# Router logits computed transposed in two column tiles and folded back by a matmul, with the low-part normalisation and the first gather reordered

A Trainium2 kernel in raw Bass, reviewed for correctness before it was run.

## The reference

~~~python
import jax, jax.numpy as jnp
from jax import lax
import numpy as np
D_MODEL = 1024
BATCH = 1
SEQ = 512
DEPTH = 1
CHUNK = 64
GMLP_BLOCK = 128
GMLP_GROUPS = 8
GMLP_WIDTH = D_MODEL
GMLP_GROUP_WIDTH = GMLP_WIDTH // GMLP_GROUPS
HEAD_DIM = 64
N_HEADS = D_MODEL // HEAD_DIM
N_KV_HEADS = 4
WINDOW = 128
WINDOW_CHUNKS = WINDOW // CHUNK
ATTN_WIDTH = N_HEADS * HEAD_DIM
KV_WIDTH = N_KV_HEADS * HEAD_DIM
IN_SPLITS = (GMLP_WIDTH, GMLP_WIDTH, ATTN_WIDTH, KV_WIDTH, KV_WIDTH, D_MODEL, D_MODEL)
IN_WIDTH = sum(IN_SPLITS)
N_GROUPS = 4
EXPERTS_PER_GROUP = 8
N_EXPERTS = N_GROUPS * EXPERTS_PER_GROUP
TOP_K = 2
D_EXPERT = D_MODEL // 2
EPS = 1e-6
NEG_INF = -1e30
kernel_name = "hybrid_gmlp_swa_hmoe_block"
def rmsnorm(x, g):
    xf = x.astype(jnp.float32)
    r = lax.rsqrt(jnp.mean(xf * xf, axis=-1, keepdims=True) + EPS)
    return (xf * r).astype(x.dtype) * g
def layernorm(x, g, b):
    xf = x.astype(jnp.float32)
    mu = jnp.mean(xf, axis=-1, keepdims=True)
    var = jnp.mean(jnp.square(xf - mu), axis=-1, keepdims=True)
    return ((xf - mu) * lax.rsqrt(var + EPS)).astype(x.dtype) * g + b
def alibi_slopes(n_heads):
    return np.power(2.0, -8.0 * (np.arange(n_heads) + 1) / n_heads).astype(np.float32)
def gmlp_spatial_gating(u, v, ln_g, ln_b, w_s, b_s):
    B, S, _ = v.shape
    nb = S // GMLP_BLOCK
    vn = layernorm(v, ln_g, ln_b).reshape(B, nb, GMLP_BLOCK, GMLP_GROUPS, GMLP_GROUP_WIDTH)
    pos_chunk = np.arange(GMLP_BLOCK) // CHUNK
    mask = pos_chunk[None, :] <= pos_chunk[:, None]
    w = jnp.where(mask[None], w_s, jnp.zeros_like(w_s))
    sv = jnp.einsum('gij,bnjgc->bnigc', w, vn) + b_s.T[None, None, :, :, None]
    return u * sv.reshape(B, S, GMLP_WIDTH)
def sliding_window_attention(q, k, v, sinks):
    B, S = q.shape[:2]
    nc = S // CHUNK
    rep = N_HEADS // N_KV_HEADS
    band = WINDOW_CHUNKS * CHUNK
    qb = q.reshape(B, nc, CHUNK, N_KV_HEADS, rep, HEAD_DIM)
    pad = ((0, 0), ((WINDOW_CHUNKS - 1) * CHUNK, 0), (0, 0), (0, 0))
    kc = jnp.pad(k, pad).reshape(B, nc + WINDOW_CHUNKS - 1, CHUNK, N_KV_HEADS, HEAD_DIM)
    vc = jnp.pad(v, pad).reshape(B, nc + WINDOW_CHUNKS - 1, CHUNK, N_KV_HEADS, HEAD_DIM)
    kband = jnp.concatenate([kc[:, w:w + nc] for w in range(WINDOW_CHUNKS)], axis=2)
    vband = jnp.concatenate([vc[:, w:w + nc] for w in range(WINDOW_CHUNKS)], axis=2)
    scores = jnp.einsum('bnqkrd,bnskd->bnkrqs', qb, kband,
                        preferred_element_type=jnp.float32) * (HEAD_DIM ** -0.5)
    qpos = (WINDOW_CHUNKS - 1) * CHUNK + np.arange(CHUNK)
    kpos = np.arange(band)
    dist = np.abs(qpos[:, None] - kpos[None, :]).astype(np.float32)
    alibi = -alibi_slopes(N_HEADS).reshape(N_KV_HEADS, rep, 1, 1) * dist
    valid = (np.arange(nc)[:, None] + kpos[None, :] // CHUNK - (WINDOW_CHUNKS - 1)) >= 0
    scores = jnp.where(valid[None, :, None, None, None, :], scores + alibi, NEG_INF)
    sink = sinks.astype(jnp.float32).reshape(1, 1, N_KV_HEADS, rep, 1, 1)
    m = jnp.maximum(jnp.max(scores, axis=-1, keepdims=True), sink)
    p = jnp.exp(scores - m)
    denom = jnp.sum(p, axis=-1, keepdims=True) + jnp.exp(sink - m)
    probs = (p / denom).astype(v.dtype)
    out = jnp.einsum('bnkrqs,bnskd->bnqkrd', probs, vband)
    return out.reshape(B, S, ATTN_WIDTH)
def hierarchical_moe(x, w_rg, b_rg, w_re, b_re, w_gate, w_up, w_down):
    B, S, D = x.shape
    n = B * S
    xf = x.reshape(n, D)
    glog = (xf @ w_rg + b_rg).astype(jnp.float32)
    gprob = jax.nn.softmax(glog, axis=-1)
    gsel = jnp.argmax(glog, axis=-1)
    pg = jnp.take_along_axis(gprob, gsel[:, None], axis=-1)
    elog_all = (xf @ w_re + b_re).astype(jnp.float32).reshape(n, N_GROUPS, EXPERTS_PER_GROUP)
    elog = jnp.take_along_axis(elog_all, gsel[:, None, None], axis=1)[:, 0]
    topv, topi = lax.top_k(elog, TOP_K)
    tw = jax.nn.softmax(topv, axis=-1) * pg
    eid = gsel[:, None] * EXPERTS_PER_GROUP + topi
    combine = jnp.sum(jax.nn.one_hot(eid, N_EXPERTS, dtype=jnp.float32) * tw[..., None], axis=1)
    combine = combine.astype(x.dtype)
    y = jnp.zeros_like(xf)
    for e in range(N_EXPERTS):
        h = jax.nn.silu(xf @ w_gate[e]) * (xf @ w_up[e])
        y = y + combine[:, e:e + 1] * (h @ w_down[e])
    return y.reshape(B, S, D)
def setup_inputs(seed: int = 0) -> dict:
    key = jax.random.key(seed)
    ks = jax.random.split(key, 24)
    f32 = jnp.float32
    L = DEPTH
    def nrm(k, shape, scale):
        return jax.random.normal(k, shape, f32) * scale
    return {
        "x": nrm(ks[0], (BATCH, SEQ, D_MODEL), 1.0),
        "norm_mix_g": 1.0 + nrm(ks[1], (L, D_MODEL), 0.02),
        "w_in": nrm(ks[2], (L, D_MODEL, IN_WIDTH), D_MODEL ** -0.5),
        "gate_bias": nrm(ks[3], (L, 2 * D_MODEL), 0.1),
        "gmlp_ln_g": 1.0 + nrm(ks[4], (L, GMLP_WIDTH), 0.02),
        "gmlp_ln_b": nrm(ks[5], (L, GMLP_WIDTH), 0.02),
        "gmlp_w_s": nrm(ks[6], (L, GMLP_GROUPS, GMLP_BLOCK, GMLP_BLOCK), 0.5 * GMLP_BLOCK ** -0.5),
        "gmlp_b_s": 1.0 + nrm(ks[7], (L, GMLP_GROUPS, GMLP_BLOCK), 0.1),
        "attn_sinks": nrm(ks[8], (L, N_HEADS), 0.5),
        "w_branch_a": nrm(ks[9], (L, GMLP_WIDTH, D_MODEL), GMLP_WIDTH ** -0.5),
        "w_branch_b": nrm(ks[10], (L, ATTN_WIDTH, D_MODEL), ATTN_WIDTH ** -0.5),
        "w_out": nrm(ks[11], (L, D_MODEL, D_MODEL), D_MODEL ** -0.5),
        "norm_ffn_g": 1.0 + nrm(ks[12], (L, D_MODEL), 0.02),
        "w_router_group": nrm(ks[13], (L, D_MODEL, N_GROUPS), D_MODEL ** -0.5),
        "b_router_group": nrm(ks[14], (L, N_GROUPS), 0.01),
        "w_router_expert": nrm(ks[15], (L, D_MODEL, N_EXPERTS), D_MODEL ** -0.5),
        "b_router_expert": nrm(ks[16], (L, N_EXPERTS), 0.01),
        "w_gate": nrm(ks[17], (L, N_EXPERTS, D_MODEL, D_EXPERT), D_MODEL ** -0.5),
        "w_up": nrm(ks[18], (L, N_EXPERTS, D_MODEL, D_EXPERT), D_MODEL ** -0.5),
        "w_down": nrm(ks[19], (L, N_EXPERTS, D_EXPERT, D_MODEL), D_EXPERT ** -0.5),
        "norm_final_g": 1.0 + nrm(ks[20], (D_MODEL,), 0.02),
    }
def reference(x, norm_mix_g, w_in, gate_bias, gmlp_ln_g, gmlp_ln_b, gmlp_w_s, gmlp_b_s,
              attn_sinks, w_branch_a, w_branch_b, w_out, norm_ffn_g, w_router_group,
              b_router_group, w_router_expert, b_router_expert, w_gate, w_up, w_down,
              norm_final_g):
    B, S, _ = x.shape
    split_idx = [int(i) for i in np.cumsum(IN_SPLITS)[:-1]]
    h = x
    for l in range(DEPTH):
        xn = rmsnorm(h, norm_mix_g[l])
        proj = xn @ w_in[l]
        zu, zv, q, k, va, ga, gb = jnp.split(proj, split_idx, axis=-1)
        u = jax.nn.gelu(zu, approximate=False)
        v = jax.nn.gelu(zv, approximate=False)
        y_a = gmlp_spatial_gating(u, v, gmlp_ln_g[l], gmlp_ln_b[l], gmlp_w_s[l], gmlp_b_s[l]) @ w_branch_a[l]
        att = sliding_window_attention(q.reshape(B, S, N_HEADS, HEAD_DIM),
                                       k.reshape(B, S, N_KV_HEADS, HEAD_DIM),
                                       va.reshape(B, S, N_KV_HEADS, HEAD_DIM),
                                       attn_sinks[l])
        y_b = att @ w_branch_b[l]
        gates = jax.nn.sigmoid(jnp.concatenate([ga, gb], axis=-1) + gate_bias[l])
        g_a, g_b = jnp.split(gates, 2, axis=-1)
        h = h + (g_a * y_a + g_b * y_b) @ w_out[l]
        hn = rmsnorm(h, norm_ffn_g[l])
        h = h + hierarchical_moe(hn, w_router_group[l], b_router_group[l], w_router_expert[l],
                                 b_router_expert[l], w_gate[l], w_up[l], w_down[l])
    return rmsnorm(h, norm_final_g)
_drawn_inputs = setup_inputs
def setup_inputs(seed=0):
    import zlib
    import numpy as np
    out = dict(_drawn_inputs(seed))
    spreads = {}
    factors = {'gmlp_ln_g': 3.913,
     'gmlp_ln_b': 4.912,
     'attn_sinks': 3.509,
     'b_router_group': 4.166,
     'b_router_expert': 3.314,
     'norm_final_g': 2.95}
    for name, (base, spread) in spreads.items():
        noise = np.random.default_rng([zlib.crc32(name.encode()), seed]).standard_normal(out[name].shape)
        drawn = base * np.exp(spread * noise) if base else spread * noise
        out[name] = __import__('jax').numpy.asarray(drawn.astype(out[name].dtype))
    for name, factor in factors.items():
        out[name] = (out[name] * factor).astype(out[name].dtype)
    return out
~~~

## The kernel before

This version passed the check below.

Parts that the change does not touch are left out, as marked.

~~~python
from collections import namedtuple
from contextlib import ExitStack
import numpy as np
import concourse.bass as bass
from concourse import mybir
F32 = mybir.dt.float32
F32R = mybir.dt.float32r
BF16 = mybir.dt.bfloat16
I32 = mybir.dt.int32
ALU = mybir.AluOpType
ACT = mybir.ActivationFunctionType
AX = mybir.AxisListType
P = 128
EPS = 1e-6
MASKED = -1e30
SPACED = 512.0
KB = 1024
def build_block(nc, x, norm_mix_g, w_in, gate_bias, gmlp_ln_g, gmlp_ln_b, gmlp_w_s, gmlp_b_s,
                attn_sinks, w_branch_a, w_branch_b, w_out, norm_ffn_g, w_router_group,
                b_router_group, w_router_expert, b_router_expert, w_gate, w_up, w_down,
                norm_final_g, out):
    _, SEQ, D = x.shape
    TT = SEQ // P
    KT = D // P
    GROUPS = gmlp_w_s.shape[1]
    H = attn_sinks.shape[1]
    KVW = (w_in.shape[2] - 5 * D) // 2
    HD = D // H
    KVH = KVW // HD
    REP = H // KVH
    CHUNKS = SEQ // HD
    NG = w_router_group.shape[2]
    NE = w_router_expert.shape[2]
    EPG = NE // NG
    DE = w_gate.shape[3]
    FT = DE // P
    ROWS = 64
    OV_PAIRS = -(-((2 * SEQ - NE) // ROWS) // 2)
    OV_TILES = 2 * OV_PAIRS
    MAX_OV = SEQ // ROWS - 1
    NR = NG + NE
    SCALE = float(HD) ** -0.5
    slopes = [float(np.float32(2.0 ** (-8.0 * (h + 1) / H))) for h in range(H)]
    FIXED = 4
    SORTED = NE - FIXED
    LIGHT = 12
    LIGHT_ROWS = ROWS // 2
    HEAVY = SORTED - LIGHT
    RUNS = LIGHT // 4
    HEAVY_RUN = HEAVY // (RUNS - 1)
    RUN = 1 + HEAVY_RUN // 2
    ITERS = FIXED // 2 + HEAVY // 2 + RUNS
    LAST = ITERS - 1
    GATHERS = -(-ITERS // 2)
    OV_ROW = GATHERS * 2 * P
    OVER_AT = FIXED // 2 + 1
    QUAD_ROUNDS = [FIXED // 2 + RUN * b for b in range(RUNS)]
    PLACE_ROW = [P + RUN * P * (p // HEAVY_RUN) + ROWS * (p % HEAVY_RUN) for p in range(HEAVY)]
    PLACE_ROW += [RUN * P * (p // 4) + LIGHT_ROWS * (p % 4) for p in range(LIGHT)]
    ROW_JUMPS = [(p, PLACE_ROW[p] - PLACE_ROW[p - 1] - (ROWS if p <= HEAVY else LIGHT_ROWS)) for p in range(1, SORTED)]
# ... lines 61 to 98 left out
    vec_rows = at("vec_rows", [5 * KT, P], F32, 214)
    ident = at("ident", [P, P], F32, 218)
    small = at("small", [P, 220], F32, 218.5)
    R = [at(f"R{u}", [P, 8 * DE], F32, kb) for u, kb in enumerate((0, 32, 48, 64, 16, 80, 144, 160))]
    first_gate = at("first_gate", [P, 8 * DE], F32, 8)
    gate_rest = at("gate_rest", [P, 2 * DE], F32, 200)
    first_down = [at(f"first_down{half}", [P, 4 * DE], F32, kb) for half, kb in enumerate((24, 136))]
    hn_hi = at("hn_hi", [P, TT, KT, P], F32R, 96)
    hn_lo = at("hn_lo", [P, TT, KT, P], F32R, 112)
    hg = at("hg", [P, TT, KT, P], F32, 128)
    hgT = [at(f"hgT{j}", [P, KT, 2 * P], F32, 144 + 8 * j) for j in range(2)]
    packT = at("packT", [P, KT, 2 * P], F32, 128)
    y_hi = at("y_hi", [P, D], F32R, 136)
    y_lo = at("y_lo", [P, D], F32R, 140)
    h_tok = at("h_tok", [P, TT, D], F32, 176)
    ffn_g = at("ffn_g", [P, D], F32, 192)
    w_router = at("w_router", [P, KT, NR], F32, 196)
    squares = at("squares", [P, 512], F32, 216)
    logits = at("logits", [P, TT, NR], F32, 198)
    b_router = at("b_router", [P, NR], F32, 198.5625)
    onehot = at("onehot", [P, TT, 2 * P], F32R, 192)
    onehotT = [at(f"onehotT{b}", [P, SEQ], F32R, kb) for b, kb in enumerate((196, 206))]
    silu_g = at("silu_g", [P, DE], F32, 200)
    actT = at("actT", [P, FT, P], F32, 200)
    act_rows = at("act_rows", [P, FT, P], F32, 202)
    sort_cmp = at("sort_cmp", [P, SORTED, SORTED], F32, 192)
    order_cmp = at("order_cmp", [1, SORTED, SORTED], F32, 192)
    weight_b = at("weight_b", [P, 2 * P], F32, 205)
    row_iota = at("row_iota", [P, 2 * P], F32, 213)
    weight_a = at("weight_a", [P, TT, 2 * P], F32, 214)
    final_g = at("final_g", [P, D], F32, 208)
    result = at("result", [P, TT, D], F32, 32)
    square_of = at("square_of", [P, 8, 512], F32, 0)
    taken = [0]
# ... lines 133 to 146 left out
    def temp(name, shape, dt=F32):
# ... lines 148 to 150 left out
        return at(name, shape, dt, room[0] - n)
    em, rank, beyond = (temp(f"route{i}", [P, TT, NE]) for i in range(3))
    sel, cand = (temp(f"route_p{i}", [P, 2, TT, NE]) for i in range(2))
    picked = at("picked", [P, TT, NE], BF16, 205)
# ... lines 155 to 173 left out
    with ctx:
        bank = [ctx.enter_context(nc.psum_tensor(f"bank{i}", [P, 512], F32)) for i in range(8)]
        def sem(name):
            return ctx.enter_context(nc.semaphore(name))
        WIDE, TALL = 4, 8
# ... lines 179 to 220 left out
        ZV, Q, KVA, ZU, GA, GB, WO = 0, 4, 8, 10, 14, 22, 30
        UNITS = len(units)
# ... lines 223 to 238 left out
        wsT_psum, wsT_ready, ln_ready = sem("wsT_psum"), sem("wsT_ready"), sem("ln_ready")
        va_psum, va_ready, kT_cleared = sem("va_psum"), sem("va_ready"), sem("kT_cleared")
        sv_done, sp_ready = sem("sv_done"), sem("sp_ready")
        alibi_ready, scores_done, scores_read, negmax_ready = (
            sem(n) for n in ("alibi_ready", "scores_done", "scores_read", "negmax_ready"))
        exp_done, probs_ready, turned, probsT_ready = (
            sem(n) for n in ("exp_done", "probs_ready", "turned", "probsT_ready"))
        pv_done, att_ready, merged_ready, h_ready = (
            sem(n) for n in ("pv_done", "att_ready", "merged_ready", "h_ready"))
        dve_step = sem("dve_step")
        hsq_summed, hg_ready, hgT_psum, hgT_a, hgT_b, rstd_ready = (
            sem(n) for n in ("hsq_summed", "hg_ready", "hgT_psum", "hgT_a", "hgT_b", "rstd_ready"))
        hn_hi_ready, hn_lo_ready = sem("hn_hi_ready"), sem("hn_lo_ready")
        router_scaled, logits_done, hgT_c = sem("router_scaled"), sem("logits_done"), sem("hgT_c")
        logits_ready = sem("logits_ready")
        route_sub, route_exp, picked_ready, choices_spread, ranks_done, routed = (
            sem(n) for n in ("route_sub", "route_exp", "picked_ready", "choices_spread", "ranks_done", "routed"))
        slot_loaded = [sem(f"slot_loaded{s}") for s in range(4)]
        over_slot_loaded = [sem(f"over_slot_loaded{s}") for s in range(4)]
        over_pair_free = sem("over_pair_free")
        Line = namedtuple("Line", "row_step onehot_ready pack_done pack_a pack_b gate_done up_done silu_ready rows_ready "
                          "rows_turned actT_ready y_left down_done y_hi_ready y_lo_ready weights_turned "
                          "row_weight_ready onehotT_ready spread_done h_added")
        main = Line(*(sem(name) for name in Line._fields))
        over = Line(*(sem("over_" + name) for name in Line._fields))
        ysq_summed, y_gained, out_stored = sem("ysq_summed"), sem("y_gained"), sem("out_stored")
        final_g_psum, final_g_ready = sem("final_g_psum"), sem("final_g_ready")
        y_mean_ready, y_root_ready = sem("y_mean_ready"), sem("y_root_ready")
        y_rstd_ready, last_spread = sem("y_rstd_ready"), sem("last_spread")
        result_low, result_high = sem("result_low"), sem("result_high")
        ranks_read, first_onehot, first_weights = sem("ranks_read"), sem("first_onehot"), sem("first_weights")
# ... lines 270 to 289 left out
        PACK_BANKS = (2, 3, 7, 4)
        SPREAD_BANKS = ((2, 3, 5, 6), (7, 0, 1, 2))
        FINAL = ((0, 0, 2), (0, 1, 3), (0, 2, 0), (0, 3, 1), (1, 0, 7), (1, 1, 4), (1, 2, 5), (1, 3, 6))
# ... lines 293 to 296 left out
        STEPS_DONE = len(steps)
        LAST_STEPS = (STEPS_DONE - 2, STEPS_DONE - 1)
        LAST_PARTS = ((0, 2, 0, 2), (2, 4, 0, 1), (2, 3, 1, 2), (3, 4, 1, 2))
        assert STEPS_DONE % 4 == 0
        PARTED = {0: 48, 4: 48, 5: 64, 6: 64, 7: 64, 10: 64}
# ... lines 302 to 306 left out
        STEPS = 2 * CHUNKS
# ... lines 308 to 311 left out
        def _(sp):
# ... lines 313 to 318 left out
            def flat(w, e):
                return w[0, e].rearrange("(p c) n -> p (c n)", p=P)
            def load_half(k, s, w, e, half):
                part = slice(half * 4 * DE, (half + 1) * 4 * DE)
                sp.dma_start(R[2 * (k % 4) + s][:, part].rearrange("p (a n) -> p a n", a=1),
                             w[0, bass.ds(e, 1), :, :].rearrange("a (p c) n -> p a (c n)", p=P)[:, :, part]
# ... lines 325 to 342 left out
            for c in range(2, UNITS - 2):
                load_unit(c)
                if c == GB + 3:
                    sp.wait_ge(att_ready, STEPS)
                    sp.dma_start(h_tok[:, :, :], x[0].rearrange("(t p) d -> p t d", p=P)).then_inc(x_reloaded, 16)
                    for dst, src in ((ffn_g[:, :], norm_ffn_g[0].partition_broadcast(P)),
                                     (w_router[:, :, 0:NG], w_router_group[0].rearrange("(c p) n -> p c n", p=P)),
                                     (w_router[:, :, NG:NR], w_router_expert[0].rearrange("(c p) n -> p c n", p=P)),
                                     (b_router[:, 0:NG], b_router_group[0].partition_broadcast(P)),
# ... lines 352 to 367 left out
            sp.dma_start(R[7][:, :], flat(w_gate, 3)).then_inc(slot_loaded[3], 16)
            sp.wait_ge(logits_done, TT)
            sp.dma_start(R[6][:, :], flat(w_gate, 2)).then_inc(slot_loaded[3], 16)
            sp.wait_ge(hn_lo_ready, TT)
# ... lines 372 to 385 left out
            DONE = (main.gate_done, main.up_done, main.down_done)
            HALF_DONE = gate_half_done, up_half_done, down_half_done
# ... lines 388 to 443 left out
        def _(pool):
            pool.memset(ident[:, :], 0.0).then_inc(ident_made, 1)
            pool.wait_ge(ident_made, 1)
            pool.affine_select(out=ident[:, :], in_=ident[:, :], compare_op=ALU.not_equal, fill=1.0, base=0,
# ... lines 448 to 450 left out
            pool.iota(row_iota[:, :], pattern=[[1, 2 * P]], base=0, channel_multiplier=0,
                      allow_small_or_imprecise_dtypes=True).then_inc(route_iotas_made, 1)
            pool.iota(expert_iota[:, :], pattern=[[1, NE]], base=0, channel_multiplier=0,
                      allow_small_or_imprecise_dtypes=True).then_inc(route_iotas_made, 1)
            pool.iota(first_row[:, :], pattern=[[ROWS, NE]], base=0, channel_multiplier=0,
                      allow_small_or_imprecise_dtypes=True).then_inc(route_iotas_made, 1)
            pool.iota(ov_iota[:, :], pattern=[[1, NE]], base=0, channel_multiplier=0,
                      allow_small_or_imprecise_dtypes=True).then_inc(route_iotas_made, 1)
            pool.iota(spaced_iota[:, :], pattern=[[int(SPACED), FIXED], [1, ROWS]], base=0, channel_multiplier=0,
                      allow_small_or_imprecise_dtypes=True).then_inc(route_iotas_made, 1)
            pool.iota(spaced_row[:, :], pattern=[[int(SPACED) // P, NE]], base=0, channel_multiplier=0,
                      allow_small_or_imprecise_dtypes=True).then_inc(route_iotas_made, 1)
            pool.memset(all_ones[:, :], 1.0).then_inc(route_iotas_made, 1)
            turns = place_at.rearrange("q (b j) -> q b j", b=RUNS)
            pool.iota(turns[:, :, 0:4], pattern=[[4, RUNS], [1, 4]], base=HEAVY, channel_multiplier=0,
                      allow_small_or_imprecise_dtypes=True).then_inc(route_iotas_made, 1)
            pool.iota(turns[:, :, 4:], pattern=[[HEAVY_RUN, RUNS], [1, HEAVY_RUN]], base=0, channel_multiplier=0,
                      allow_small_or_imprecise_dtypes=True).then_inc(route_iotas_made, 1)
            pool.wait_ge(route_iotas_made, 9)
            pool.affine_select(out=earlier[:, :], in_=all_ones[:, :], compare_op=ALU.is_gt, fill=0.0, base=0,
                               pattern=[[1, P]], channel_multiplier=-1).then_inc(route_iotas_made, 1)
        @block.tensor
        def _(pe):
            pe.wait_ge(ident_made, 2)
            pe.wait_ge(vecs_loaded, 16 * 4)
            pe.transpose(bank[0][:, 0:5 * KT], vec_rows[:, :], ident[0:5 * KT, 0:5 * KT]).then_inc(vecs_psum, 1)
            for t in range(TT):
                pe.wait_ge(x_normed, t + 1)
# ... lines 479 to 549 left out
            def attention_slot(s):
# ... lines 551 to 565 left out
                if 3 <= s < STEPS + 3:
                    pair, n = step_of(s - 3)
                    pe.wait_ge(probsT_ready, s - 2)
                    pe.wait_ge(att_ready, s - 3)
                    keys = slice(0, P if n else HD)
                    values = va_odd[keys, n // 2 - 1, :] if n and n % 2 == 0 else va_even[keys, n // 2, :]
                    for side in range(2):
                        kv = 2 * pair + side
                        mm = pe.matmul(bank[7][side * HD:(side + 1) * HD, 0:REP * HD], values[:, kv * HD:(kv + 1) * HD],
                                       probsT[(s - 3) % 2][keys, :, side * HD:(side + 1) * HD], start=True, stop=True)
                    mm.then_inc(pv_done, 1)
                if 2 <= s < STEPS + 2:
                    _, n = step_of(s - 2)
                    keys = slice(0 if n else HD, P)
                    pe.wait_ge(probs_ready, s - 1)
                    if s >= 4:
                        pe.wait_ge(probsT_ready, s - 3)
                    for r in range(REP):
                        mm = pe.transpose(bank[5 + s % 2][0:P if n else HD, r * P:(r + 1) * P], probs[s % 2][:, r, keys], ident[:, :])
                    mm.then_inc(turned, 1)
            for c in range(ZV, Q):
# ... lines 587 to 590 left out
                if c == 1:
                    pe.wait_ge(consts_loaded, 16 * 6)
                    for g in range(GROUPS):
                        mm = pe.transpose(bank[6 + g // 4][:, (g % 4) * P:(g % 4 + 1) * P], ws_nat[:, g, :], ident[:, :])
                    mm.then_inc(wsT_psum, 1)
            for c in range(Q, ZU):
                for m in range(2):
                    act_tile(c, m, 8 + 2 * (c - Q) + m)
            for c in range(ZU, GA):
                for m in range(2):
                    g = 2 * (c - ZU) + m
                    act_tile(c, m, 20 + g)
                    if g == 0:
                        pe.wait_ge(wsT_ready, 1)
                        pe.wait_ge(act_tile_read, 20)
                        for j in range(2):
                            for t in range(TT):
                                mm = pe.transpose(bank[6 + j][:, t * P:(t + 1) * P], vaT[:, j, t * P:(t + 1) * P], ident[:, :])
                        mm.then_inc(va_psum, 1)
                        for j in range(2):
                            for t in range(TT - 1):
                                mm = pe.transpose(bank[4 + j][:, t * P:(t + 1) * P],
                                                  vaT[:, j, t * P + HD:(t + 1) * P + HD], ident[:, :])
                        mm.then_inc(va_psum, 1)
                    pe.wait_ge(ln_ready, TT)
                    pe.wait_ge(gate_used, g)
                    for b in range(TT):
                        mm = pe.matmul(bank[2][:, b * P:(b + 1) * P], v_tok[:, b, g * P:(g + 1) * P], wsT[:, g, :],
                                       start=True, stop=True)
                    mm.then_inc(sv_done, 1)
                    if g >= 5:
# ... lines 622 to 644 left out
            def turn_h(t):
                pe.wait_ge(h_ready, TT + t + 1)
                if t >= 2:
                    pe.wait_ge(hgT_a, t - 1)
                    pe.wait_ge(hgT_b, t - 1)
                for c in range(KT):
                    mm = pe.transpose(bank[4 + 2 * (t % 2) + c // 4][:, (c % 4) * P:(c % 4 + 1) * P],
                                      h_tok[:, t, c * P:(c + 1) * P], ident[:, :])
                mm.then_inc(hgT_psum, 1)
            def route(t):
                pe.wait_ge(hgT_a, t + 1)
                if t < TT - 1:
                    pe.wait_ge(hgT_b, t + 1)
                else:
                    pe.wait_ge(hgT_c, 1)
                for c in range(KT):
                    mm = pe.matmul(bank[t][:, 0:NR], hgT[t // 2][:, c, (t % 2) * P:(t % 2 + 1) * P],
                                   w_router[:, c, :], start=(c == 0), stop=(c == KT - 1))
                mm.then_inc(logits_done, 1)
            def turn_first_tiles():
                for t in range(2):
                    turn_h(t)
            for c in range(WO, UNITS):
                wide_unit(c, c % 2, mgT_hi, mgT_lo, dve_tile_done, turn_first_tiles if c == UNITS - 1 else None)
            pe.wait_ge(router_scaled, 1)
            route(0)
            turn_h(2)
            route(1)
            turn_h(3)
            route(2)
            route(3)
            def keep_warm(n):
                for _ in range(n):
                    pe.matmul(bank[4][:, :], ident[:, :], h_tok[:, 0, 0:512], start=True, stop=True)
            keep_warm(5)
            pe.wait_ge(route_iotas_made, 10)
            pe.wait_ge(picked_ready, 1)
            pe.wait_ge(h_ready, 2 * TT)
            for t in range(TT):
                dst = bank[5][:, t * NE:(t + 1) * NE]
                pe.matmul(dst, all_ones[:, :], spaced_row[:, :], start=True, stop=False)
                for tp in range(t + 1):
                    mm = pe.matmul(dst, earlier[:, :] if tp == t else all_ones[:, :],
                                   picked[:, tp, :], start=False, stop=(tp == t))
            mm.then_inc(ranks_done, 1)
            for t in range(TT):
                mm = pe.matmul(bank[6][:, 0:NE], all_ones[:, :], picked[:, t, :], start=(t == 0), stop=(t == TT - 1))
            mm.then_inc(ranks_done, 1)
            def gather_first():
                def add_part(part, t, c):
                    last = part is hn_lo and t == TT - 1
                    mm = pe.matmul(bank[PACK_BANKS[c // 2]][:, (c % 2) * 2 * P:(c % 2 + 1) * 2 * P],
                                   part[:, t, c, :], onehot[:, t, :], start=(part is hn_hi and t == 0 and c % 2 == 0),
                                   stop=last, skip_group_check=True)
                    if last and c % 2 == 1:
                        mm.then_inc(main.pack_done, 1)
                def add_high(t):
                    pe.wait_ge(first_onehot, t + 1)
                    pe.wait_ge(hn_hi_ready, t + 1)
                    for c in range(KT):
                        add_part(hn_hi, t, c)
                def add_low(t):
                    pe.wait_ge(hn_lo_ready, t + 1)
                    for c in range(KT):
                        add_part(hn_lo, t, c)
                add_high(0)
                add_low(0)
                for t in range(1, TT):
                    add_high(t)
                add_low(1)
                pe.wait_ge(hn_lo_ready, TT)
                for c in range(KT):
                    for t in (2, 3):
                        add_part(hn_lo, t, c)
            def gather_rows(line, g):
                pe.wait_ge(line.onehot_ready, g)
                for c in range(KT):
                    for t in range(TT):
                        for part in (hn_hi, hn_lo):
                            mm = pe.matmul(bank[PACK_BANKS[c // 2]][:, (c % 2) * 2 * P:(c % 2 + 1) * 2 * P],
                                           part[:, t, c, :], onehot[:, t, :],
                                           start=(t == 0 and part is hn_hi), stop=(t == TT - 1 and part is hn_lo))
                    if c % 2 == 1:
                        mm.then_inc(line.pack_done, 1)
# ... lines 729 to 747 left out
            def turn_weights(line, odd):
                for t in range(TT):
                    mm = pe.transpose(bank[7][:, t * P:(t + 1) * P], weight_a[:, t, odd * P:(odd + 1) * P], ident[:, :])
                mm.then_inc(line.weights_turned, 1)
            def turn_rows(line, i):
                pe.wait_ge(line.rows_ready, i + 1)
                for c in range(FT):
                    mm = pe.transpose(bank[4][:, c * P:(c + 1) * P], act_rows[:, c, :], ident[:, :])
                mm.then_inc(line.rows_turned, 1)
            def project_down(line, slots, i, added, half_done=None):
# ... lines 758 to 798 left out
            def spread(line, i, n, odd):
# ... lines 800 to 802 left out
                for t in range(TT):
                    if n == 1 and t == TT - 1:
                        pe.wait_ge(line.h_added, 8 * i + 1)
                    dst = bank[SPREAD_BANKS[n][t]][:, :]
                    pe.matmul(dst, onehotT[odd][:, t * P:(t + 1) * P], y_hi[:, n * 512:(n + 1) * 512], start=True, stop=False)
                    pe.matmul(dst, onehotT[odd][:, t * P:(t + 1) * P], y_lo[:, n * 512:(n + 1) * 512],
                              start=False, stop=True).then_inc(line.spread_done, 1)
            def start_final(j):
                n, t, b = FINAL[j]
# ... lines 812 to 815 left out
            def low_final(j):
                n, t, b = FINAL[j]
                pe.matmul(bank[b][:, :], onehotT[LAST % 2][:, t * P:(t + 1) * P], y_lo[:, n * 512:(n + 1) * 512],
                          start=False, stop=True).then_inc(last_spread, 1)
            def fill(n, b=3):
                pe.matmul(bank[b][:, 0:n], ident[:, :], h_tok[:, 0, 0:n], start=True, stop=True)
# ... lines 822 to 915 left out
        def _(act):
# ... lines 917 to 922 left out
            def split_hi(c):
                act.wait_ge(unit_loaded[c % 2], landed[c])
                if c >= 2:
                    wait_unit_used(act, c - 2)
                act.activation(whi[c % 2][:, :], raw[c % 2][:, :], ACT.Copy).then_inc(hi_split, 1)
            def start_unit(c):
                if c + 1 < UNITS:
# ... lines 930 to 935 left out
            def attention_slot(s):
                if 2 <= s < STEPS + 2:
# ... lines 938 to 942 left out
                    act.activation(probsT[s % 2][keys, :, :], bank[5 + s % 2][keys, :].rearrange("k (r q) -> k r q", r=REP),
                                   ACT.Copy).then_inc(probsT_ready, 1)
                if s < STEPS:
                    _, n = step_of(s)
# ... lines 947 to 964 left out
            for k in range(KT):
                act.wait_ge(xnT_psum, k + 1)
                act.activation(xnT_hi[:, k, :], bank[4 + k % 4][:, :], ACT.Copy, scale=mix_g[:, k:k + 1]).then_inc(xhi_ready, 1)
                if k == WIDE - 1:
                    split_hi(1)
# ... lines 970 to 977 left out
            for c in range(Q, ZU):
                start_unit(c)
                for m in range(2):
# ... lines 981 to 984 left out
                    if 8 <= j < 10:
                        act.activation(kT[0][0:HD, j - 8, :], bank[j % 2][0:HD, :], ACT.Copy)
                        act.activation(kT[1][HD:P, j - 8, :], bank[j % 2][HD:P, :], ACT.Copy).then_inc(act_tile_read, 1)
                    else:
                        dst = qT[:, j, :] if j < 8 else vaT[:, j - 10, :]
                        act.activation(dst, bank[j % 2][:, :], ACT.Copy).then_inc(act_tile_read, 1)
            for c in range(ZU, GA):
                start_unit(c)
# ... lines 993 to 1014 left out
            def square_h(n, t):
# ... lines 1016 to 1018 left out
                act.activation(squares[:, :], h_tok[:, t, n * 512:(n + 1) * 512], ACT.Square, scale=float(D) ** -0.5,
                               accum_out=half_sq[:, TT * n + t:TT * n + t + 1]).then_inc(hsq_summed, 1)
            def copy_hgT(t, half):
                act.wait_ge(hgT_psum, t + 1)
                act.activation(hgT[t // 2][:, 4 * half:4 * half + 4, (t % 2) * P:(t % 2 + 1) * P],
                               bank[4 + 2 * (t % 2) + half][:, :].rearrange("p (c q) -> p c q", c=4),
                               ACT.Copy).then_inc(hgT_c if half else hgT_a, 1)
            for t in range(TT):
                square_h(0, t)
            square_h(1, 0)
            square_h(1, 1)
            def scale_h(t):
                act.wait_ge(rstd_ready, t // 2 + 1)
                act.wait_ge(hg_ready, TT + t + 1)
                act.activation(hn_hi[:, t, :, :], hg[:, t, :, :], ACT.Copy, scale=rstd[:, t:t + 1]).then_inc(hn_hi_ready, 1)
            copy_hgT(0, 0)
            copy_hgT(1, 0)
            square_h(1, 2)
            scale_h(0)
            scale_h(1)
            square_h(1, 3)
            copy_hgT(2, 0)
            copy_hgT(3, 0)
            copy_hgT(3, 1)
            scale_h(2)
            scale_h(3)
            act.wait_ge(route_sub, 1)
            act.activation(gexp[:, :, :], gexp[:, :, :], ACT.Exp).then_inc(route_exp, 1)
            act.wait_ge(route_sub, 2)
            act.activation(r4[5], r4[5], ACT.Exp).then_inc(route_exp, 1)
            def copy_pack(line, g):
                for c in (0, 4):
                    act.wait_ge(line.pack_done, 4 * g + c // 2 + 1)
                    act.activation(packT[:, c:c + 2, :], bank[PACK_BANKS[c // 2]][:, :].rearrange("p (c q) -> p c q", c=2),
                                   ACT.Copy).then_inc(line.pack_a, 1)
            def expert_pair(line, i, odd):
                act.wait_ge(line.gate_done, i + 1)
                act.activation(silu_g[:, :], bank[0][:, :], ACT.Silu).then_inc(line.silu_ready, 1)
                turn_and_scale(line, i, odd)
            def copy_actT(line, i):
                act.wait_ge(line.rows_turned, i + 1)
                act.activation(actT[:, :, :], bank[4][:, :].rearrange("p (c q) -> p c q", c=FT),
                               ACT.Copy).then_inc(line.actT_ready, 1)
            def high_y(line, i, odd, n):
                act.wait_ge((line.y_left, line.down_done)[n], i + 1)
                act.activation(y_hi[:, n * 512:(n + 1) * 512], bank[5 + n][:, :], ACT.Copy,
                               scale=row_weight[odd]).then_inc(line.y_hi_ready, 1)
            def turn_and_scale(line, i, odd):
# ... lines 1067 to 1087 left out
            for n in range(2):
                act.activation(final_g[:, n * 512:(n + 1) * 512], bank[1 + 3 * n][:, :], ACT.Copy).then_inc(final_g_ready, 1)
            act.activation(x_root[:, 0:1], eps_col, ACT.Sqrt)
            copy_actT(main, LAST)
# ... lines 1092 to 1098 left out
            def root_y(pair):
                part = slice(2 * pair, 2 * pair + 2)
                act.wait_ge(y_mean_ready, pair + 1)
                act.activation(x_root[:, part], mean_sq[:, part], ACT.Sqrt).then_inc(y_root_ready, 1)
            def scale_y(j):
                n, t, b = FINAL[j]
                half = result[:, t, n * 512:(n + 1) * 512]
                act.activation(half, half, ACT.Copy, scale=rstd[:, t:t + 1]).then_inc(result_high, 1)
            square_y(0)
            square_y(1)
# ... lines 1109 to 1120 left out
        def _(dve):
# ... lines 1122 to 1320 left out
            def gain_h(n, t):
                half = slice(n * 512, (n + 1) * 512)
                dve.wait_ge(h_ready, TT * n + t + 1)
                dve.tensor_tensor(hg[:, t, :, n * 64:(n + 1) * 64].rearrange("q c p -> q p c"),
                                  h_tok[:, t, half].rearrange("q (p c) -> q p c", c=KT),
                                  ffn_g[:, half].rearrange("q (p c) -> q p c", c=KT), ALU.mult).then_inc(hg_ready, 1)
            def copy_hgT(t):
                dve.wait_ge(hgT_psum, t + 1)
                dve.tensor_copy(hgT[t // 2][:, 4:8, (t % 2) * P:(t % 2 + 1) * P],
                                bank[5 + 2 * (t % 2)][:, :].rearrange("p (c q) -> p c q", c=4)).then_inc(hgT_b, 1)
            start_unit(WO)
            start_unit(WO + 1)
            dve.wait_ge(x_reloaded, 16)
            for t in range(TT):
                add_h(0, t)
            start_unit(WO + 2)
            dve.wait_ge(lo_split, UNITS)
            dve.wait_ge(late_loaded, 16 * 5)
            dve.tensor_tensor(w_router[:, :, :], w_router[:, :, :], ffn_gT.unsqueeze(2).to_broadcast([P, KT, NR]),
                              ALU.mult).then_inc(router_scaled, 1)
            for t in range(TT):
                gain_h(0, t)
            def norm_h(pair):
                part = slice(2 * pair, 2 * pair + 2)
                dve.wait_ge(hsq_summed, TT + 2 * pair + 2)
                then(dve.tensor_tensor(mean_sq[:, part], half_sq[:, part],
                                       half_sq[:, TT + 2 * pair:TT + 2 * pair + 2], ALU.add))
                inverse_root(rstd[:, part], mean_sq[:, part])
                dve.memset(root_work, 0.0).then_inc(rstd_ready, 1)
            add_h(1, 0)
            gain_h(1, 0)
            add_h(1, 1)
            gain_h(1, 1)
            norm_h(0)
            add_h(1, 2)
            copy_hgT(0)
            copy_hgT(1)
            gain_h(1, 2)
            add_h(1, 3)
            gain_h(1, 3)
            copy_hgT(2)
            norm_h(1)
            def low_h(t):
                dve.wait_ge(hn_hi_ready, t + 1)
                dve.scalar_tensor_tensor(out=hn_lo[:, t, :, :], in0=hg[:, t, :, :], scalar=rstd[:, t:t + 1],
                                         in1=hn_hi[:, t, :, :].bitcast(F32), op0=ALU.mult,
                                         op1=ALU.subtract).then_inc(hn_lo_ready, 1)
            low_h(0)
            low_h(1)
            def wide_t(a, n):
                return a.unsqueeze(2).to_broadcast([P, TT, n])
            def wide_e(a, n=NE):
                return a[:, 0:n].unsqueeze(1).to_broadcast([P, TT, n])
            dve.wait_ge(late_loaded, 16 * 5)
            for t in range(TT):
                dve.wait_ge(logits_done, t + 1)
                dve.scalar_tensor_tensor(out=logits[:, t, :], in0=bank[t][:, 0:NR], scalar=rstd[:, t:t + 1], in1=b_router[:, :],
                                         op0=ALU.mult, op1=ALU.add).then_inc(logits_ready, 1)
            dve.wait_ge(logits_ready, TT)
            dve.wait_ge(route_iotas_made, 10)
            glog, elog = logits[:, :, 0:NG], logits[:, :, NG:NR]
            gmax, best, p_group, v1, v2, gap = r4[:6]
            sel_a, sel_b = sel[:, 0, :, :], sel[:, 1, :, :]
            work = cand[:, 0, :, :]
# ... lines 1385 to 1429 left out
            def second_rows(t):
                dve.wait_ge(main.row_step, t + 1)
                dve.scalar_tensor_tensor(out=onehot[:, t, :], in0=spaced_iota[:, :], scalar=row_second[:, t:t + 1],
                                         in1=onehot[:, t, :].bitcast(F32), op0=ALU.is_equal,
                                         op1=ALU.add).then_inc(first_onehot, 1)
            pick_rows_of(ranks, 0, 1)
            first_rows(0)
            second_rows(0)
            pick_rows_of(ranks, 1, TT)
            first_rows(1)
            first_rows(2)
            second_rows(1)
            first_rows(3)
            second_rows(2)
            second_rows(3)
            for t in range(2, TT):
                low_h(t)
            def first_group_weights():
                dve.wait_ge(route_exp, 2)
                dve.tensor_scalar(v1, gap, 1.0, None, ALU.add)
                then(dve.tensor_reduce(p_group, gexp[:, :, :], AX.X, ALU.add))
                then(dve.tensor_tensor(v1, v1, p_group, ALU.mult))
                then(dve.reciprocal(w_first, v1))
                then(dve.tensor_tensor(w_second, gap, w_first, ALU.mult))
                make_weights(main, spaced_iota, 4)
                dve.memset(root_work, 0.0).then_inc(first_weights, 1)
                then(dve.tensor_copy(rank[:, :, :], ranks))
                dve.wait_ge(ranks_done, 2)
                dve.tensor_copy(count[:, :], bank[6][:, 0:NE]).then_inc(ranks_read, 1)
                dve.wait_ge(ranks_read, 1)
            def make_weights(line, numbers, made):
# ... lines 1461 to 1480 left out
            def sort_experts():
                rest = slice(FIXED, NE)
                then(dve.scalar_tensor_tensor(out=delta[:, :], in0=count[:, :], scalar=float(NE), in1=expert_iota[:, :],
                                              op0=ALU.mult, op1=ALU.add))
# ... lines 1485 to 1494 left out
            def final_rows():
                rest = slice(FIXED, NE)
                then(dve.tensor_scalar(cap[:, :], expert_iota[:, :], 0.0, float(ROWS), ALU.mult, ALU.add))
                then(dve.tensor_scalar(cap[:, rest], place[:, rest], float(HEAVY), float(ROWS - LIGHT_ROWS),
# ... lines 1499 to 1562 left out
            AHEAD = 2.0 * P * (GATHERS - OVER_AT // 2 - 1)
# ... lines 1564 to 1650 left out
_INS = ["x", "norm_mix_g", "w_in", "gate_bias", "gmlp_ln_g", "gmlp_ln_b", "gmlp_w_s", "gmlp_b_s",
# ... lines 1652 to 1654 left out
def kernel(**inputs):
# ... lines 1656 to 1659 left out
    for name in _INS:
        a = np.ascontiguousarray(inputs[name])
        arrays[name] = a
        args.append(nc.dram_tensor(name, a.shape, mybir.dt.from_np(a.dtype), kind="ExternalInput").ap())
    shape = arrays["x"].shape
    args.append(nc.dram_tensor("out", shape, F32, kind="ExternalOutput").ap())
# ... lines 1666 to 1669 left out
~~~

## The change

The router product used 36-column outputs with the activations as weights. The new code makes `w_router` the stationary operand, so even and odd contraction slices accumulate in two column tiles, at partitions 0 and 64 of one bank. ScalarE copies both partial results into a zeroed `logitsT`. One matmul against `fold`, two stacked identities, then adds the halves and turns them back to token rows. The low residuals `low_h(0)` and `low_h(1)` move off the path to the logits, and `gather_first` consumes all high parts before any low part.

~~~diff
--- before.py
+++ after.py
@@ -113,8 +113,10 @@
     h_tok = at("h_tok", [P, TT, D], F32, 176)
     ffn_g = at("ffn_g", [P, D], F32, 192)
     w_router = at("w_router", [P, KT, NR], F32, 196)
     squares = at("squares", [P, 512], F32, 216)
+    logitsT = at("logitsT", [P, TT, P], F32, 214)
+    fold = at("fold", [P, NR], F32, 219.53125)
     logits = at("logits", [P, TT, NR], F32, 198)
     b_router = at("b_router", [P, NR], F32, 198.5625)
     onehot = at("onehot", [P, TT, 2 * P], F32R, 192)
     onehotT = [at(f"onehotT{b}", [P, SEQ], F32R, kb) for b, kb in enumerate((196, 206))]
@@ -250,8 +252,9 @@
             sem(n) for n in ("hsq_summed", "hg_ready", "hgT_psum", "hgT_a", "hgT_b", "rstd_ready"))
         hn_hi_ready, hn_lo_ready = sem("hn_hi_ready"), sem("hn_lo_ready")
         router_scaled, logits_done, hgT_c = sem("router_scaled"), sem("logits_done"), sem("hgT_c")
         logits_ready = sem("logits_ready")
+        logitsT_done, logitsT_copied, logitsT_cleared = (sem(n) for n in ("logitsT_done", "logitsT_copied", "logitsT_cleared"))
         route_sub, route_exp, picked_ready, choices_spread, ranks_done, routed = (
             sem(n) for n in ("route_sub", "route_exp", "picked_ready", "choices_spread", "ranks_done", "routed"))
         slot_loaded = [sem(f"slot_loaded{s}") for s in range(4)]
         over_slot_loaded = [sem(f"over_slot_loaded{s}") for s in range(4)]
@@ -657,23 +660,30 @@
                     pe.wait_ge(hgT_b, t + 1)
                 else:
                     pe.wait_ge(hgT_c, 1)
                 for c in range(KT):
-                    mm = pe.matmul(bank[t][:, 0:NR], hgT[t // 2][:, c, (t % 2) * P:(t % 2 + 1) * P],
-                                   w_router[:, c, :], start=(c == 0), stop=(c == KT - 1))
-                mm.then_inc(logits_done, 1)
+                    mm = pe.matmul(bank[t][c % 2 * 64:c % 2 * 64 + NR, P:2 * P], w_router[:, c, :],
+                                   hgT[t // 2][:, c, (t % 2) * P:(t % 2 + 1) * P], start=(c < 2), stop=(c >= KT - 2))
+                mm.then_inc(logitsT_done, 1)
+            def turn_logits(t):
+                pe.wait_ge(logitsT_copied, 2 * t + 2)
+                pe.matmul(bank[t][:, 0:NR], logitsT[:, t, :], fold[:, :], start=True, stop=True).then_inc(logits_done, 1)
             def turn_first_tiles():
                 for t in range(2):
                     turn_h(t)
             for c in range(WO, UNITS):
                 wide_unit(c, c % 2, mgT_hi, mgT_lo, dve_tile_done, turn_first_tiles if c == UNITS - 1 else None)
-            pe.wait_ge(router_scaled, 1)
+            pe.wait_ge(router_scaled, 2)
             route(0)
+            route(1)
             turn_h(2)
-            route(1)
             turn_h(3)
             route(2)
+            turn_logits(0)
+            turn_logits(1)
             route(3)
+            turn_logits(2)
+            turn_logits(3)
             def keep_warm(n):
                 for _ in range(n):
                     pe.matmul(bank[4][:, :], ident[:, :], h_tok[:, 0, 0:512], start=True, stop=True)
             keep_warm(5)
@@ -706,12 +716,11 @@
                 def add_low(t):
                     pe.wait_ge(hn_lo_ready, t + 1)
                     for c in range(KT):
                         add_part(hn_lo, t, c)
-                add_high(0)
+                for t in range(TT):
+                    add_high(t)
                 add_low(0)
-                for t in range(1, TT):
-                    add_high(t)
                 add_low(1)
                 pe.wait_ge(hn_lo_ready, TT)
                 for c in range(KT):
                     for t in (2, 3):
@@ -1036,11 +1045,21 @@
             square_h(1, 2)
             scale_h(0)
             scale_h(1)
             square_h(1, 3)
+            def copy_logitsT(t):
+                act.wait_ge(logitsT_done, t + 1)
+                for half in range(2):
+                    part = slice(half * 64, half * 64 + NR)
+                    act.activation(logitsT[part, t, :], bank[t][part, P:2 * P], ACT.Copy).then_inc(logitsT_copied, 1)
+            act.wait_ge(logitsT_cleared, 1)
+            copy_logitsT(0)
             copy_hgT(2, 0)
+            copy_logitsT(1)
             copy_hgT(3, 0)
             copy_hgT(3, 1)
+            copy_logitsT(2)
+            copy_logitsT(3)
             scale_h(2)
             scale_h(3)
             act.wait_ge(route_sub, 1)
             act.activation(gexp[:, :, :], gexp[:, :, :], ACT.Exp).then_inc(route_exp, 1)
@@ -1337,8 +1356,10 @@
             dve.wait_ge(lo_split, UNITS)
             dve.wait_ge(late_loaded, 16 * 5)
             dve.tensor_tensor(w_router[:, :, :], w_router[:, :, :], ffn_gT.unsqueeze(2).to_broadcast([P, KT, NR]),
                               ALU.mult).then_inc(router_scaled, 1)
+            dve.memset(logitsT[:, :, :], 0.0).then_inc(logitsT_cleared, 1)
+            dve.tensor_tensor(fold[:, :], ident[:, 0:NR], ident[:, 64:64 + NR], ALU.add).then_inc(router_scaled, 1)
             for t in range(TT):
                 gain_h(0, t)
             def norm_h(pair):
                 part = slice(2 * pair, 2 * pair + 2)
@@ -1364,10 +1385,8 @@
                 dve.wait_ge(hn_hi_ready, t + 1)
                 dve.scalar_tensor_tensor(out=hn_lo[:, t, :, :], in0=hg[:, t, :, :], scalar=rstd[:, t:t + 1],
                                          in1=hn_hi[:, t, :, :].bitcast(F32), op0=ALU.mult,
                                          op1=ALU.subtract).then_inc(hn_lo_ready, 1)
-            low_h(0)
-            low_h(1)
             def wide_t(a, n):
                 return a.unsqueeze(2).to_broadcast([P, TT, n])
             def wide_e(a, n=NE):
                 return a[:, 0:n].unsqueeze(1).to_broadcast([P, TT, n])
@@ -1441,9 +1460,9 @@
             second_rows(1)
             first_rows(3)
             second_rows(2)
             second_rows(3)
-            for t in range(2, TT):
+            for t in range(TT):
                 low_h(t)
             def first_group_weights():
                 dve.wait_ge(route_exp, 2)
                 dve.tensor_scalar(v1, gap, 1.0, None, ALU.add)
~~~

## The check

The check is the build for the chip, then a run in the instruction-level simulator with its race detector on. The run must end, and the outputs must be finite and agree with the reference within bounds. The ways it can end:

A. it passes
B. a data race: two accesses to the same memory (SBUF, PSUM or DRAM) that nothing orders, a PSUM bank conflict among them
C. a semaphore race: a wait that different increments can meet, or an increment or clear that is not ordered with a wait and can change what the wait sees
D. deadlock or hang: instructions wait on each other for ever, whether the build finds the cycle, the simulator stops, or the run times out
E. NaN or inf turns up in an output or on the way
F. wrong values: finite, but they differ from the reference by more than the check allows
G. a read of memory that was never written or still holds another tile's data, or an access out of bounds
H. the build refuses the kernel: no space, an operand or instruction that the hardware rules do not allow, or a check of the builder such as low-precision accumulation
I. the chip stops the program with an error

## The review, before the run

**PSUM groups in `route`.** Even `c` writes partitions 0..35 and odd `c` writes 64..99, both in columns 128..255 of `bank[t]`. The two groups are open together, with `start=(c < 2)` and `stop=(c >= KT - 2)`. The Trainium skill's PSUM page says a start clears one bank times the quadrants written. Here those are quadrants 0–1 and 2–3, so `c=1` does not erase the sum of `c=0`. Each group has four matmuls, closed at `c=6` and `c=7`. The remaining risk is a group check that looks at banks only. An output at partition 64 already occurs in attention (`bank[7][side * HD:...]`).

**Fold.** `fold[k, j]` is 1 for `k=j` and `k=64+j`, so `logitsT.T @ fold` adds both halves. Rows 36..63 and 100..127 are read too, but `dve.memset(logitsT[:, :, :], 0.0)` covers them. ScalarE waits for `logitsT_cleared` before writing, and PE waits for ScalarE, so the zeros reach PE transitively. `fold` is covered by `pe.wait_ge(router_scaled, 2)`: two increments, both from VectorE.

**Bank reuse.** `turn_logits(t)` starts a new group in `bank[t]`, which clears bits there. It first waits for `logitsT_copied >= 2*t + 2`, and ScalarE makes two increments per tile in order 0..3, so both reads are over. VectorE reads columns 0..35 only after `logits_done >= t + 1`. `route(1)` now precedes `turn_h(2)`. Its `hgT_b >= 2` wait still implies `add_h(1, 2)`, which VectorE issues before `copy_hgT(0)`, so no earlier reader of banks 0..2 is lost. `route(2)` and `route(3)` remain behind `turn_h(3)`.

**Deadlock.**
- ScalarE reaches `copy_logitsT(0)` after `scale_h(1)` and `square_h(1, 3)`. These need only VectorE work that does not depend on the router.
- PE `route(0)` and `route(1)` need copies that ScalarE and VectorE issue earlier.
- `route(2)` needs `copy_hgT(2, 0)`, which sits behind `copy_logitsT(0)` only.
- `turn_logits(1)` needs `copy_logitsT(1)`, which needs `route(1)`.
- `route(3)` needs `copy_hgT(3, 0)` and `copy_hgT(3, 1)`, both ahead of `copy_logitsT(2)`.
- `scale_h(2)` and `scale_h(3)` follow and feed `low_h` later. No cycle appears.

**Moved `low_h`.** The order is still 0,1,2,3, so each `hn_lo_ready` count means the same tile. In `gather_first`, the start flags belong to `add_high(0)`, which stays first. The last part is still `hn_lo` with `t == TT - 1`, so `pack_done` still follows every read. `packT` (128..136 KB) overlays `hg` tiles 0 and 1, but it is written only after `pack_done`, hence after all four `low_h`. The load over 136..144 is for tiles 2 and 3, whose place did not move. VectorE loses its early `hn_hi_ready` waits, but `logits_done >= 1` now implies the same ScalarE progress.

**Addresses.** `logitsT` takes 214..216 KB, between `row_iota` (213..214) and `squares` (216..218). `vec_rows` at 214 was consumed by the first transpose. `weight_a` (214..218) is written after all of `logits_done`. `fold` takes 219.53125..219.671875, past the end of `small` at 219.359375. The hidden allocations cannot be checked. The 176-byte gap looks like a 160-byte neighbour after alignment, which suggests the next free address.

**Other reuse.** The load of `R[6]` over `hgT` waits for `logits_done` TT. This now follows `route(3)` by a whole matmul, so it is safe.

**Numerics.** All operands are fp32. The sum is regrouped into even plus odd slices, and a changed expert choice would need a near tie.

**Least trusted place.** The hidden tenants of the `logitsT` and `fold` addresses come first, then the group check on the interleaved tiles.

A 0.76, B 0.07, C 0.01, D 0.02, E 0.01, F 0.05, G 0.03, H 0.04, I 0.01

Forecast: A

## The result

The version passed the check. It also gave the right result on a Trainium2 chip.

## An earlier try

An earlier version of this change failed with a data race:

~~~text
PsumBankConflict: PSUM bank conflict (core 0): PE WRITE(bank0) and the earlier PE WRITE(bank0) both use PSUM bank 0, partitions 0-31, and nothing orders them: the earlier instruction is PE instruction #2000 and engine PE is only synchronized with PE instructions through #1983. PSUM collision: two Tensor Engine matmuls from different row tiles (stationary operands at SBUF partitions 0 and 64, tiling mode 64x128) write the same PSUM bank quadrant (partitions 0-127 and 0-127) without ordering. The PE array runs different row tiles of one tiling mode concurrently; on trn2 this is NRT error 1004 (PSUM_COLLISION) at 4 or more fp32 columns per matmul and silently wrong sums at 1-2 columns. Order the two with a semaphore wait, or put them on different banks. (neuron-cc's scheduler fences such pairs, in a pass concourse does not run; Tile serializes the accesses to each PSUM bank.)
Prior Instruction I-3390 :  PE Matmult wait:S[logitsT_copied]>=2 out=[dt.float32@bank0_set:[[512, 128], [1, 36]]] in=[dt.float32@ident_90_set:[[128, 36], [1, 36]], dt.float32@logitsT_116_set:[[512, 36], [1, 128]]] start_tensor_calc=True stop_tensor_calc=False tile_size=(64, 128) tile_position=(0, 0) 
[cut]
~~~

From that version to this one:

~~~diff
--- before.py
+++ after.py
@@ -109,18 +109,19 @@
     hgT = [at(f"hgT{j}", [P, KT, 2 * P], F32, 144 + 8 * j) for j in range(2)]
     packT = at("packT", [P, KT, 2 * P], F32, 128)
     y_hi = at("y_hi", [P, D], F32R, 136)
     y_lo = at("y_lo", [P, D], F32R, 140)
     h_tok = at("h_tok", [P, TT, D], F32, 176)
     ffn_g = at("ffn_g", [P, D], F32, 192)
     w_router = at("w_router", [P, KT, NR], F32, 196)
     squares = at("squares", [P, 512], F32, 216)
     logitsT = at("logitsT", [P, TT, P], F32, 214)
+    fold = at("fold", [P, NR], F32, 219.53125)
     logits = at("logits", [P, TT, NR], F32, 198)
     b_router = at("b_router", [P, NR], F32, 198.5625)
     onehot = at("onehot", [P, TT, 2 * P], F32R, 192)
     onehotT = [at(f"onehotT{b}", [P, SEQ], F32R, kb) for b, kb in enumerate((196, 206))]
     silu_g = at("silu_g", [P, DE], F32, 200)
     actT = at("actT", [P, FT, P], F32, 200)
     act_rows = at("act_rows", [P, FT, P], F32, 202)
     sort_cmp = at("sort_cmp", [P, SORTED, SORTED], F32, 192)
     order_cmp = at("order_cmp", [1, SORTED, SORTED], F32, 192)
@@ -246,19 +247,19 @@
             sem(n) for n in ("exp_done", "probs_ready", "turned", "probsT_ready"))
         pv_done, att_ready, merged_ready, h_ready = (
             sem(n) for n in ("pv_done", "att_ready", "merged_ready", "h_ready"))
         dve_step = sem("dve_step")
         hsq_summed, hg_ready, hgT_psum, hgT_a, hgT_b, rstd_ready = (
             sem(n) for n in ("hsq_summed", "hg_ready", "hgT_psum", "hgT_a", "hgT_b", "rstd_ready"))
         hn_hi_ready, hn_lo_ready = sem("hn_hi_ready"), sem("hn_lo_ready")
         router_scaled, logits_done, hgT_c = sem("router_scaled"), sem("logits_done"), sem("hgT_c")
         logits_ready = sem("logits_ready")
-        logitsT_done, logitsT_copied = sem("logitsT_done"), sem("logitsT_copied")
+        logitsT_done, logitsT_copied, logitsT_cleared = (sem(n) for n in ("logitsT_done", "logitsT_copied", "logitsT_cleared"))
         route_sub, route_exp, picked_ready, choices_spread, ranks_done, routed = (
             sem(n) for n in ("route_sub", "route_exp", "picked_ready", "choices_spread", "ranks_done", "routed"))
         slot_loaded = [sem(f"slot_loaded{s}") for s in range(4)]
         over_slot_loaded = [sem(f"over_slot_loaded{s}") for s in range(4)]
         over_pair_free = sem("over_pair_free")
         Line = namedtuple("Line", "row_step onehot_ready pack_done pack_a pack_b gate_done up_done silu_ready rows_ready "
                           "rows_turned actT_ready y_left down_done y_hi_ready y_lo_ready weights_turned "
                           "row_weight_ready onehotT_ready spread_done h_added")
         main = Line(*(sem(name) for name in Line._fields))
@@ -659,28 +660,25 @@
                     pe.wait_ge(hgT_b, t + 1)
                 else:
                     pe.wait_ge(hgT_c, 1)
                 for c in range(KT):
                     mm = pe.matmul(bank[t][c % 2 * 64:c % 2 * 64 + NR, P:2 * P], w_router[:, c, :],
                                    hgT[t // 2][:, c, (t % 2) * P:(t % 2 + 1) * P], start=(c < 2), stop=(c >= KT - 2))
                 mm.then_inc(logitsT_done, 1)
             def turn_logits(t):
                 pe.wait_ge(logitsT_copied, 2 * t + 2)
-                for half in range(2):
-                    part = slice(half * 64, half * 64 + NR)
-                    mm = pe.matmul(bank[t][:, 0:NR], logitsT[part, t, :], ident[part, part], start=(half == 0), stop=(half == 1))
-                mm.then_inc(logits_done, 1)
+                pe.matmul(bank[t][:, 0:NR], logitsT[:, t, :], fold[:, :], start=True, stop=True).then_inc(logits_done, 1)
             def turn_first_tiles():
                 for t in range(2):
                     turn_h(t)
             for c in range(WO, UNITS):
                 wide_unit(c, c % 2, mgT_hi, mgT_lo, dve_tile_done, turn_first_tiles if c == UNITS - 1 else None)
-            pe.wait_ge(router_scaled, 1)
+            pe.wait_ge(router_scaled, 2)
             route(0)
             route(1)
             turn_h(2)
             turn_h(3)
             route(2)
             turn_logits(0)
             turn_logits(1)
             route(3)
             turn_logits(2)
@@ -1047,18 +1045,19 @@
             square_h(1, 2)
             scale_h(0)
             scale_h(1)
             square_h(1, 3)
             def copy_logitsT(t):
                 act.wait_ge(logitsT_done, t + 1)
                 for half in range(2):
                     part = slice(half * 64, half * 64 + NR)
                     act.activation(logitsT[part, t, :], bank[t][part, P:2 * P], ACT.Copy).then_inc(logitsT_copied, 1)
+            act.wait_ge(logitsT_cleared, 1)
             copy_logitsT(0)
             copy_hgT(2, 0)
             copy_logitsT(1)
             copy_hgT(3, 0)
             copy_hgT(3, 1)
             copy_logitsT(2)
             copy_logitsT(3)
             scale_h(2)
             scale_h(3)
@@ -1352,18 +1351,20 @@
             start_unit(WO + 1)
             dve.wait_ge(x_reloaded, 16)
             for t in range(TT):
                 add_h(0, t)
             start_unit(WO + 2)
             dve.wait_ge(lo_split, UNITS)
             dve.wait_ge(late_loaded, 16 * 5)
             dve.tensor_tensor(w_router[:, :, :], w_router[:, :, :], ffn_gT.unsqueeze(2).to_broadcast([P, KT, NR]),
                               ALU.mult).then_inc(router_scaled, 1)
+            dve.memset(logitsT[:, :, :], 0.0).then_inc(logitsT_cleared, 1)
+            dve.tensor_tensor(fold[:, :], ident[:, 0:NR], ident[:, 64:64 + NR], ALU.add).then_inc(router_scaled, 1)
             for t in range(TT):
                 gain_h(0, t)
             def norm_h(pair):
                 part = slice(2 * pair, 2 * pair + 2)
                 dve.wait_ge(hsq_summed, TT + 2 * pair + 2)
                 then(dve.tensor_tensor(mean_sq[:, part], half_sq[:, part],
                                        half_sq[:, TT + 2 * pair:TT + 2 * pair + 2], ALU.add))
                 inverse_root(rstd[:, part], mean_sq[:, part])
                 dve.memset(root_work, 0.0).then_inc(rstd_ready, 1)
~~~

## Which parts matter

Each of these was run through the same check:

- the change without its part at lines 710 to 1043 (from `add_high(0)`) of the kernel before: deadlocked ("DeadlockException: Deadlock detected! / simulate(): machine quiescent with 19 timeline(s) still parked — deadlock: /   core 0 I-322: parked on SemWait { wait: SyncWait { sync_type: semaphore, id: 160, ant_name: Some("logits_done"), wait_mode: sem_ge_imm, wait_value: Some(4), wait_reg: None }, receive_overhead_ns: 0 }")
- the change without its part at lines 1341 to 1341 (from `for t in range(TT):`) of the kernel before: deadlocked ("DeadlockException: Deadlock detected! / simulate(): machine quiescent with 17 timeline(s) still parked — deadlock: /   core 0 I-322: parked on SemWait { wait: SyncWait { sync_type: semaphore, id: 160, ant_name: Some("logits_done"), wait_mode: sem_ge_imm, wait_value: Some(4), wait_reg: None }, receive_overhead_ns: 0 }")

## Why

The earlier try and this version share `route` and differ mainly in how the two half sums are added.

**One row tile for the fold.** The earlier `turn_logits` issued two matmuls into `bank[t][:, 0:NR]`, with stationary operands `logitsT[part, t, :]` at partitions 0 and 64. The detector stopped it: "two Tensor Engine matmuls from different row tiles (stationary operands at SBUF partitions 0 and 64, tiling mode 64x128) write the same PSUM bank quadrant". Issue order on one engine did not count as ordering there.

The new line is `pe.matmul(bank[t][:, 0:NR], logitsT[:, t, :], fold[:, :], start=True, stop=True)`. It contracts all 128 partitions in one instruction, so there is no second row tile. `fold` has ones at `k = j` and `k = 64 + j`, so the sum happens inside the array.

**`route` splits columns, not rows.** `w_router[:, c, :]` always spans 128 partitions, and of the partitions only the output's start changes, `c % 2 * 64`. Outputs 0..35 and 64..99 touch quadrants 0–1 and 2–3. By the Trainium skill's PSUM page a start clears bits only in the quadrants it writes, so `start=(c < 2)` opens each group without harming the other. `route` is unchanged between the two versions. The reported instruction waits on `logitsT_copied`, so the earlier run had already passed `route(0)`.

**One increment for two column tiles.** `logitsT_done` rides on the matmul of `c = 7`, while partitions 0..35 end with `c = 6`. The TensorE page of the Trainium skill says matmuls complete in program order, so the last one covers both.

**Zeros for the wider read.** Reading all of `logitsT` takes in rows 36..63 and 100..127, which no copy writes. `dve.memset(logitsT[:, :, :], 0.0)` fills them, and `act.wait_ge(logitsT_cleared, 1)` puts it before the copies. `fold` is zero on those rows, but a NaN times zero is NaN. Dropping only the memset, with its wait, was not run.

**Counts.** VectorE raises `router_scaled` twice and PE waits for 2. Without the part that holds the memset and `fold`, it rises once. PE stops before `route(0)`, `logits_done` stays 0, and the parked wait for 4 fits `sp.wait_ge(logits_done, TT)`. In that run ScalarE's `logitsT_cleared` wait has no producer either.

Without the part spanning `gather_first` and the ScalarE copies, PE gets through `route(2)` and stops in `turn_logits(0)` at `logitsT_copied >= 2`. Nothing raises that semaphore, and the same wait for `logits_done` is parked. These runs show that the waits need their producers. They say nothing about `gather_first` alone, since both edits were removed together.

**Bank reads.** `turn_logits(t)` writes the bank that ScalarE read. The wait for `2 * t + 2` is exact, as each tile gives two increments in tile order. For tiles 1 to 3 a wait for `2 * t + 1` would leave the second read unordered with the write (for tile 0, `route(2)` has already waited for the later `copy_hgT(2, 0)`); not run.

**No cycle.** ScalarE places `copy_hgT(2, 0)` after `copy_logitsT(0)`, which from PE needs only `route(0)`. `route(2)` needs that `hgT` copy, and PE reaches `turn_logits(0)` only afterwards.

**Not settled.** The other tenants of the `logitsT` and `fold` addresses are partly in lines left out; the pass with the race detector is the evidence there. No run isolates the moved `low_h` or the new order in `gather_first`.

## On a chip

A simulator pass leaves open whether real PSUM keeps two open groups apart in one bank, and whether regrouped fp32 sums could tip a near tie in the routing. The first rests on the quadrant rule above, and a lost partial sum raises no error; the second rests on the code. This version also gave the right result on a Trainium2 chip, so neither fault showed in that run.

## The review in hindsight

The forecast was right. The deciding steps were the quadrant argument for `route`, "so `c=1` does not erase the sum of `c=0`", and the count of `logitsT_copied` against `2 * t + 2`.

There is one real flaw. The section on the fold treats it as arithmetic plus zeroed rows, and the bank section compares PE writes only with ScalarE and VectorE reads. It never asks whether two PE matmuls could collide with each other. That was the hazard of the earlier try, and the review passed over the reason that `logitsT[:, t, :]` spans 128 partitions: a single row tile.

It also took the completion of `c = 6` under an increment on `c = 7` for granted; program-order completion of matmuls closes that. The doubt about a group check that looks at banks only was fair, and the run closed it.

## What to carry to other kernels

When a matmul is split into array tiles, ask which side is split. Outputs at different start partitions are column tiles; where they share a bank, check that the quadrants they write are disjoint. Stationary operands at different partitions are row tiles, and two of one tiling mode on one bank quadrant have to be ordered or separated, for example by a wait, an explicit drain, another bank, or, as here, one full-height matmul over a stacked identity. If the full-height form is chosen, zero every row that no piece fills, those after the last piece included, and order that clear before the copies.
